# A change to a kernel

A Trainium2 kernel in Tile. Each change is traced through the code before it is run; then its result is given, and at the end why.

## The inputs

From the reference program:

~~~python
D_MODEL = 1024
BATCH = 1
SEQ = 1024
DEPTH = 2
HEAD_DIM = 64
ROT_DIM = HEAD_DIM // 4
ROPE_THETA = 500000.0
Q_BLOCK = 128
EPS = 1e-6
FOX_HEADS = D_MODEL // (2 * HEAD_DIM)
FOX_WIDTH = FOX_HEADS * HEAD_DIM
FOX_FGATE_BIAS = 3.0
DIFF_V_DIM = 2 * HEAD_DIM
DIFF_HEADS = D_MODEL // (2 * DIFF_V_DIM)
DIFF_WIDTH = DIFF_HEADS * DIFF_V_DIM
DSA_HEADS = D_MODEL // (2 * HEAD_DIM)
DSA_NOPE = HEAD_DIM - ROT_DIM
DSA_WIDTH = DSA_HEADS * HEAD_DIM
DSA_KV_RANK = 128
IDX_HEADS = 4
IDX_DIM = 64
IDX_TOPK_MAX = 256
SB_HEADS = D_MODEL // (2 * HEAD_DIM)
SB_WIDTH = SB_HEADS * HEAD_DIM
D_FF = 2816
CONV_WIDTH = 3
EVEN_SPLITS = (FOX_WIDTH, FOX_WIDTH, FOX_WIDTH, FOX_HEADS,
               DIFF_WIDTH, DIFF_WIDTH, DIFF_WIDTH)
ODD_SPLITS = (DSA_WIDTH, DSA_KV_RANK, ROT_DIM, IDX_HEADS * IDX_DIM, IDX_HEADS, IDX_DIM,
              SB_WIDTH, SB_WIDTH, SB_WIDTH)
EVEN_IN = sum(EVEN_SPLITS)
ODD_IN = sum(ODD_SPLITS)
N_EVEN = (DEPTH + 1) // 2
N_ODD = DEPTH // 2
def setup_inputs(seed: int = 0) -> dict:
    key = jax.random.key(seed)
    ks = jax.random.split(key, 24)
    f32 = jnp.float32
    def nrm(k, shape, scale):
        return jax.random.normal(k, shape, f32) * scale
    return {
        "x": nrm(ks[0], (BATCH, SEQ, D_MODEL), 1.0),
        "positions": jnp.broadcast_to(jnp.arange(SEQ, dtype=jnp.int32), (BATCH, SEQ)),
        "attn_norm": 1.0 + nrm(ks[1], (DEPTH, D_MODEL), 0.02),
        "ffn_norm": 1.0 + nrm(ks[2], (DEPTH, D_MODEL), 0.02),
        "final_norm": 1.0 + nrm(ks[3], (D_MODEL,), 0.02),
        "ev_w_in": nrm(ks[4], (N_EVEN, D_MODEL, EVEN_IN), D_MODEL ** -0.5),
        "ev_fgate_b": FOX_FGATE_BIAS + nrm(ks[5], (N_EVEN, FOX_HEADS), 0.1),
        "ev_lambda_q1": nrm(ks[6], (N_EVEN, HEAD_DIM), 0.1),
        "ev_lambda_k1": nrm(ks[7], (N_EVEN, HEAD_DIM), 0.1),
        "ev_lambda_q2": nrm(ks[8], (N_EVEN, HEAD_DIM), 0.1),
        "ev_lambda_k2": nrm(ks[9], (N_EVEN, HEAD_DIM), 0.1),
        "ev_subln": 1.0 + nrm(ks[10], (N_EVEN, DIFF_V_DIM), 0.02),
        "ev_w_out": nrm(ks[11], (N_EVEN, D_MODEL, D_MODEL), D_MODEL ** -0.5),
        "od_w_in": nrm(ks[12], (N_ODD, D_MODEL, ODD_IN), D_MODEL ** -0.5),
        "od_kv_norm": 1.0 + nrm(ks[13], (N_ODD, DSA_KV_RANK), 0.02),
        "od_w_uk": nrm(ks[14], (N_ODD, DSA_KV_RANK, DSA_HEADS, DSA_NOPE), DSA_KV_RANK ** -0.5),
        "od_w_uv": nrm(ks[15], (N_ODD, DSA_KV_RANK, DSA_HEADS, HEAD_DIM), DSA_KV_RANK ** -0.5),
        "od_w_out": nrm(ks[16], (N_ODD, D_MODEL, D_MODEL), D_MODEL ** -0.5),
        "ffn_w_in": nrm(ks[17], (DEPTH, D_MODEL, 2 * D_FF), D_MODEL ** -0.5),
        "ffn_conv_w": nrm(ks[18], (DEPTH, CONV_WIDTH, 2 * D_FF), CONV_WIDTH ** -0.5),
        "ffn_conv_b": nrm(ks[19], (DEPTH, 2 * D_FF), 0.02),
        "ffn_w_out": nrm(ks[20], (DEPTH, D_FF, D_MODEL), D_FF ** -0.5),
    }
def setup_inputs(seed=0):
    import zlib
    import numpy as np
    out = dict(_drawn_inputs(seed))
    spreads = {}
    factors = {'ffn_norm': 2.899,
     'final_norm': 8.975,
     'ev_fgate_b': 35.48,
     'ev_lambda_q1': 3.25,
     'ev_lambda_k2': 8.0,
     'ev_subln': 3.816,
     'od_kv_norm': 8.0,
     'ffn_conv_b': 2.997}
    for name, (base, spread) in spreads.items():
        noise = np.random.default_rng([zlib.crc32(name.encode()), seed]).standard_normal(out[name].shape)
        drawn = base * np.exp(spread * noise) if base else spread * noise
        out[name] = __import__('jax').numpy.asarray(drawn.astype(out[name].dtype))
    for name, factor in factors.items():
        out[name] = (out[name] * factor).astype(out[name].dtype)
    return out
~~~

## The kernel

This version passes the check below. Parts that the changes do not touch are left out, as marked.

~~~python
import math
from contextlib import ExitStack
import numpy as np
import concourse.bass as bass
import concourse.tile as tile
from concourse import mybir
F32 = mybir.dt.float32
# ... lines 8 to 13 stand in the diff
PSUM = bass.MemoryType.PSUM
DRAM = bass.MemoryType.DRAM
P = 128
D = 1024
S = 1024
NT = S // P
KT = D // P
HD = 64
ROT = 16
FF = 2816
NF = FF // P
# ... lines 25 to 31 stand in the diff
    def __init__(self, ctx, tc, A, out, dbg):
        self.tc, self.nc, self.A, self.out, self.dbg = tc, tc.nc, A, out, dbg
        self.ctx = ctx
        ep = ctx.enter_context
        self.cst = ep(tc.tile_pool(name="cst", bufs=1))
        self.ps = ep(tc.tile_pool(name="ps", bufs=1, space=PSUM))
        self.dr = ep(tc.tile_pool(name="dr", bufs=1, space=DRAM))
        self.hp = ep(tc.tile_pool(name="hp", bufs=1))
# ... lines 40 to 46 stand in the diff
        self.nc.tensor.matmul(out, lhsT, rhs, start=start, stop=stop, skip_group_check=True)
    def dump(self, name, ap_dst, src):
        if self.dbg is not None and name in self.dbg:
            self.nc.sync.dma_start(ap_dst(self.dbg[name]), src)
    def consts(self):
        nc, cst, A = self.nc, self.cst, self.A
        self.identf = cst.tile([P, P], F32, name="identf")
# ... lines 54 to 56 left out
        self.identb = cst.tile([P, P], BF16, name="identb")
        nc.vector.tensor_copy(self.identb, self.identf)
        self.zeros = cst.tile([P, P], F32, name="zeros")
        nc.gpsimd.memset(self.zeros, 0.0)
        self.ones = cst.tile([P, P], F32, name="ones")
        nc.gpsimd.memset(self.ones, 1.0)
# ... lines 63 to 66 left out
        for m, base in ((self.cmaskf, 0), (self.smask, -1)):
            nc.gpsimd.memset(m, 0.0)
            nc.gpsimd.affine_select(out=m, in_=m, compare_op=ALU.is_ge, fill=NEG, base=base,
                                    pattern=[[-1, P]], channel_multiplier=1)
        nc.vector.tensor_copy(self.cmask, self.cmaskf)
        self.g_attn = cst.tile([P, 2, KT], F32, name="g_attn")
        nc.sync.dma_start(self.g_attn, A["attn_norm"])
        self.g_ffn = cst.tile([P, 2, KT], F32, name="g_ffn")
        nc.sync.dma_start(self.g_ffn, A["ffn_norm"])
        self.convw = cst.tile([P, 2, 2 * NF, 4], F32, name="convw")
        nc.sync.dma_start(self.convw[:, :, :, 0:3], A["conv_w"])
        nc.sync.dma_start(self.convw[:, :, :, 3], A["conv_b"])
        self.kvn = cst.tile([P, 1], F32, name="kvn")
        nc.sync.dma_start(self.kvn, A["kv_norm"])
        self.subln = cst.tile([P, 1], F32, name="subln")
        nc.sync.dma_start(self.subln, A["subln"])
        self.fb = cst.tile([P, 8], F32, name="fb")
        nc.sync.dma_start(self.fb, A["fgate_b"].to_broadcast([P, 8]))
        with self.tc.tile_pool(name="ct", bufs=1) as ct:
            self.rope_tables(ct)
            self.lam(ct)
    def rope_tables(self, ct):
        nc, cst = self.nc, self.cst
        pos = ct.tile([P, NT], I32, name="pos")
        nc.sync.dma_start(pos, self.A["positions"])
# ... lines 92 to 101 left out
        c3 = float(np.float32(2 * math.pi - c1 - c2))
        magic = 12582912.0
        lim = 3.1415925
        for dst, turn, shift in ((self.sin, 0.0, 0.0), (self.cos, 0.25, math.pi / 2)):
            nc.vector.tensor_scalar(kk, ang, 1.0 / (2 * math.pi), turn, op0=ALU.mult, op1=ALU.add)
            nc.vector.tensor_scalar(kk, kk, magic, None, op0=ALU.add)
            nc.vector.tensor_scalar(kk, kk, magic, None, op0=ALU.subtract)
            nc.vector.scalar_tensor_tensor(dst, kk, -c1, ang, op0=ALU.mult, op1=ALU.add)
            nc.vector.scalar_tensor_tensor(dst, kk, -c2, dst, op0=ALU.mult, op1=ALU.add)
            nc.vector.scalar_tensor_tensor(dst, kk, -c3, dst, op0=ALU.mult, op1=ALU.add)
            if shift:
                nc.vector.tensor_scalar(dst, dst, shift, None, op0=ALU.add)
            nc.vector.tensor_scalar(dst, dst, -lim, lim, op0=ALU.max, op1=ALU.min)
            nc.scalar.activation(dst, dst, AF.Sin)
    def lam(self, ct):
        nc, cst = self.nc, self.cst
        lamq = ct.tile([P, 4, HD], F32, name="lamq")
        for i, n in enumerate(("lq1", "lk1", "lq2", "lk2")):
            nc.sync.dma_start(lamq[:, i], self.A[n].to_broadcast([P, HD]))
        pr = ct.tile([P, 2, HD], F32, name="lampr")
        sm = ct.tile([P, 2], F32, name="lamsm")
        for i in range(2):
            nc.vector.tensor_tensor(pr[:, i], lamq[:, 2 * i], lamq[:, 2 * i + 1], op=ALU.mult)
            nc.vector.tensor_reduce(sm[:, i:i + 1], pr[:, i], axis=AX.X, op=ALU.add)
        nc.scalar.activation(sm, sm, AF.Exp)
        self.neglam = cst.tile([P, 1], F32, name="neglam")
        nc.vector.tensor_tensor(self.neglam, sm[:, 1:2], sm[:, 0:1], op=ALU.subtract)
        nc.vector.tensor_scalar(self.neglam, self.neglam, -LAM_INIT, None, op0=ALU.add)
    def H(self, name):
        return self.hp.tile([P, KT, 512], F32R, name=name, tag="H", bufs=4)
    def lo(self, eng, dst, src, hi):
        getattr(self.nc, eng).tensor_tensor(dst, src, hi.bitcast(F32), op=ALU.subtract)
    def wunit(self, pool, src, shape, key, bufs, hi_eng="scalar", lo_eng="gpsimd"):
        nc = self.nc
        n = 1
        for s in shape:
            n *= s
        raw = pool.tile([P] + list(shape), F32, name=f"r{key}", tag=f"r{key}", bufs=bufs[0])
        nc.sync.dma_start(raw, src)
        hi = pool.tile([P] + list(shape), F32R, name=f"h{key}", tag=f"h{key}", bufs=bufs[1])
        lo = pool.tile([P] + list(shape), F32R, name=f"l{key}", tag=f"l{key}", bufs=bufs[2])
# ... lines 143 to 148 left out
    def mean_square(self, src, n, pool):
# ... lines 150 to 152 left out
        nc.scalar.activation(sq[:, :n], src, AF.Square, accum_out=ss)
        rs = pool.tile([P, 1], F32, name="rs", tag="rs", bufs=8)
        nc.vector.tensor_scalar(rs, ss, 1.0 / n, EPS, op0=ALU.mult, op1=ALU.add)
        nc.gpsimd.tensor_tensor(rs, rs, self.mhalf[:, 0:1], op=ALU.pow)
        return rs
    def norm_half(self, xt, g, pool, names):
        nc = self.nc
        xn = []
        for x in xt:
            rs = self.mean_square(x, D, pool)
            y = pool.tile([P, D], F32, name="xn", tag="y", bufs=5)
            nc.vector.tensor_scalar(y, x, rs, None, op0=ALU.mult)
            xn.append(y)
        hh, hl = self.H("hh" + names), self.H("hl" + names)
        for d in range(KT):
            t = self.psB()
            for j in range(4):
                nc.tensor.transpose(t[:, j * P:(j + 1) * P], xn[j][:, d * P:(d + 1) * P], self.identf)
            nc.scalar.activation(hh[:, d], t, AF.Copy, scale=g[:, d:d + 1])
            nc.vector.scalar_tensor_tensor(hl[:, d], t, g[:, d:d + 1], hh[:, d].bitcast(F32),
                                           op0=ALU.mult, op1=ALU.subtract)
        return hh, hl
    def three(self, out, sh, sl, mh, ml, start, stop):
        self.mm(out, sh, mh, start, False)
        self.mm(out, sh, ml, False, False)
        self.mm(out, sl, mh, False, stop)
# ... lines 179 to 183 left out
    def proj_tok(self, units, h, t, n):
# ... lines 185 to 188 left out
        for hi, lo in units:
            for j in range(hi.shape[1]):
# ... lines 191 to 193 left out
    def new_qk(self, pool, parity):
        return pool.tile([P, S], F32R, name="qs", tag="qs", bufs=4)
    def evac_q(self, ps, QA, QB, half):
        nc = self.nc
        c = slice(half * 512, half * 512 + 512)
        nc.scalar.activation(QA[0:64, c], ps[0:64], AF.Copy, scale=0.125)
        nc.scalar.activation(QB[64:128, c], ps[64:128], AF.Copy, scale=0.125)
        nc.vector.scalar_tensor_tensor(QA[64:128, c], ps[0:64], 0.125, QA[0:64, c].bitcast(F32),
                                       op0=ALU.mult, op1=ALU.subtract)
        nc.vector.scalar_tensor_tensor(QB[0:64, c], ps[64:128], 0.125, QB[64:128, c].bitcast(F32),
                                       op0=ALU.mult, op1=ALU.subtract)
    def evac_k(self, ps, KA, KB, KL, half):
        nc = self.nc
        c = slice(half * 512, half * 512 + 512)
        nc.scalar.activation(KA[0:64, c], ps[0:64], AF.Copy)
        nc.scalar.activation(KB[64:128, c], ps[64:128], AF.Copy)
        self.lo("vector", KL[0:64, c], ps[0:64], KA[0:64, c])
        self.lo("vector", KL[64:128, c], ps[64:128], KB[64:128, c])
    def dup_k(self, KA, KB):
        self.nc.sync.dma_start(KA[64:128].bitcast(F32), KA[0:64].bitcast(F32))
        self.nc.sync.dma_start(KB[0:64].bitcast(F32), KB[64:128].bitcast(F32))
# ... lines 215 to 234 stand in the diff
        nc = self.nc
        for half in range(2):
            o = self.psB()
            b0 = 4 * half
            nk = b0 + 4
            jobs = [[(j, 0)] for j in range(nk - 2)] + [[(nk - 2, 0), (nk - 1, 256)]]
            for job in jobs:
# ... lines 242 to 244 left out
                for j, off in job:
                    q0 = max(j, b0)
                    c = off
                    if j == nk - 1:
                        nc.tensor.transpose(t[:, c:c + P], self.zeros, self.identf)
# ... lines 250 to 254 left out
                    spans.append((j, off, c))
# ... lines 256 to 260 left out
                for j, a, z in spans:
                    ps = lhs(j)
                    for m, (st, which) in enumerate(ps):
                        self.mm(o[:, 512 - (z - a):512], st, (hi if which == "hi" else lo)[:, a:z],
                                j == 0 and m == 0, j == nk - 1 and m == len(ps) - 1)
            evac(half, o)
    def evac_head(self, pool, feat):
        nc = self.nc
        def f(half, o):
            t = pool.tile([P, 512], F32, name="oa", tag="oa", bufs=1)[0:HD]
            nc.scalar.activation(t, o[64:128], AF.Copy)
            t2 = pool.tile([P, 512], F32, name="ob", tag="ob", bufs=1)[0:HD]
            nc.vector.tensor_tensor(t2, o[0:64], t, op=ALU.add)
            nc.sync.dma_start(self.OT[half][feat:feat + HD], t2)
        return f
# ... lines 276 to 289 stand in the diff
    def rope(self, v, M, t, pool):
        nc = self.nc
        c = self.cos[:, t, None, :].to_broadcast([P, M, 8])
        s = self.sin[:, t, None, :].to_broadcast([P, M, 8])
        tm = pool.tile([P, 4, M, 8], F32, name="rp", tag=f"rp{M}", bufs=2)
        x1, x2 = v[:, :, 0:8], v[:, :, 8:16]
        nc.gpsimd.tensor_tensor(tm[:, 0], x1, c, op=ALU.mult)
# ... lines 297 to 299 left out
        nc.gpsimd.tensor_tensor(x1, tm[:, 0], tm[:, 1], op=ALU.subtract)
        nc.gpsimd.tensor_tensor(x2, tm[:, 2], tm[:, 3], op=ALU.add)
    def v_split(self, ps, V, t, heads):
        nc = self.nc
        for a in range(heads // 2):
            src = ps[:, a * P:(a + 1) * P].rearrange("p (h d) -> p h d", h=2)
# ... lines 306 to 309 left out
    def even_attn(self, h):
        nc, tc, A = self.nc, self.tc, self.A
        with ExitStack() as st:
            ep = st.enter_context
            wp = ep(tc.tile_pool(name="wp", bufs=1))
            qk = ep(tc.tile_pool(name="qk", bufs=1))
            vp = ep(tc.tile_pool(name="vp", bufs=1))
            pp = ep(tc.tile_pool(name="pp", bufs=1))
            pt = ep(tc.tile_pool(name="pt", bufs=1))
            WB = (2, 2, 2)
            def unit(src, shape):
                return self.wunit(wp, src, shape, "a", WB)
            V = []
            y = pp.tile([P, NT, 8], F32, name="fy")
            for g in range(2):
                n = 264 if g == 0 else 256
                us = [unit(A["w0v"][g, u, :, :, :n], [4, n]) for u in range(2)]
                vv = [self.new_v(vp) for _ in range(2)]
                for t in range(NT):
                    o = self.proj_tok(us, h, t, n)
                    self.v_split(o, vv, t, 4)
                    if g == 0:
                        nc.vector.tensor_tensor(y[:, t], o[:, 256:264], self.fb, op=ALU.add)
                V += vv
            e = pp.tile([P, NT, 8], F32, name="fe")
            a = pp.tile([P, NT, 8], F32, name="fa")
            nc.scalar.activation(a, y, AF.Abs)
            nc.scalar.activation(e, a, AF.Exp, scale=-1.0)
            nc.scalar.activation(e, e, AF.Ln, bias=1.0)
            nc.vector.scalar_tensor_tensor(e, y, 0.0, e, op0=ALU.min, op1=ALU.subtract)
            nc.vector.tensor_scalar(e, e, -1.0, None, op0=ALU.mult)
            nf = pp.tile([P, S], F32, name="nf", tag="nb", bufs=2)[0:8]
# ... lines 342 to 346 left out
            nrow = pp.tile([P, S], F32, name="nrow", tag="nb", bufs=2)[0:8]
            nc.vector.tensor_tensor_scan(nrow, self.ones[0:8, 0:1].to_broadcast([8, S]), nf, 0.0, ALU.mult, ALU.add)
            ndr = self.dr.tile([8, S], F32, name="ndr")
            nc.sync.dma_start(ndr, nrow)
            ccol = pp.tile([P, NT, 8], F32, name="ccol")
# ... lines 352 to 354 left out
            nc.scalar.activation(ccol.rearrange("p t h -> p (t h)"), t_[:, 0:64], AF.Copy, scale=-1.0)
            def proj_pair(c):
                QA, QB = (qk.tile([P, S], F32R, name="qs", tag="qs", bufs=3) for _ in range(2))
                KA, KB = (qk.tile([P, S], F32R, name="kh", tag="kh", bufs=3) for _ in range(2))
                KL = qk.tile([P, S], F32R, name="kl", tag="kl", bufs=2)
                wq = unit(A["w0t"][2 * c], [KT, P])
                for half in range(2):
                    self.evac_q(self.proj_T(wq, h[half]), QA, QB, half)
                wk = unit(A["w0t"][2 * c + 1], [KT, P])
                for half in range(2):
                    self.evac_k(self.proj_T(wk, h[half]), KA, KB, KL, half)
                self.dup_k(KA, KB)
                return (QA, KA, KL, slice(0, 64)), (QB, KB, KL, slice(64, 128))
            def fox(hd, stk):
                nb = pp.tile([P, S], F32, name="nb", tag="nb", bufs=2)
                nc.sync.dma_start(nb, ndr[hd:hd + 1].to_broadcast([P, S]))
                pr = []
                for i in range(NT):
                    n = P * (i + 1)
                    p = self.new_p(pp, i)
                    nc.gpsimd.tensor_scalar(p, nb[:, :n], ccol[:, i, hd:hd + 1], 1.0, op0=ALU.add, op1=ALU.mult)
                    s = self.scores(i, *stk, self.cmask)
                    p, l = self.softmax_rows(pp, i, s, (p, p))
                    r = pp.tile([P, 1], F32, name="rc", tag="rc", bufs=6)
                    nc.vector.reciprocal(r, l)
                    nc.gpsimd.tensor_scalar(p, p, r, 1.0, op0=ALU.mult, op1=ALU.mult)
                    pr.append(p)
                v = V[hd // 2]
                self.av(pt, pr, lambda j: [(v[:, j, hd % 2], "hi"), (v[:, j, hd % 2], "lo")],
                        self.evac_head(pt, hd * HD))
            def diff_proj(hd):
                QA, QB = (qk.tile([P, S], F32R, name="qs", tag="qs", bufs=3) for _ in range(2))
                KA, KB = (qk.tile([P, S], F32R, name="kh", tag="kh", bufs=3) for _ in range(2))
                KL = qk.tile([P, S], F32R, name="kl", tag="kl", bufs=2)
                us = [unit(A["w0d"][hd, u], [4, 256]) for u in range(2)]
                for half in range(2):
                    xs = []
                    for t in range(4 * half, 4 * half + 4):
# ... lines 393 to 395 left out
                        self.rope(x.rearrange("p (m d) -> p m d", d=HD), 4, t, pt)
                        xs.append(x)
                    for a in range(2):
# ... lines 399 to 403 left out
                        else:
                            self.evac_k(t_, KA, KB, KL, half)
                self.dup_k(KA, KB)
                return (QA, KA, KL, slice(0, 64)), (QB, KB, KL, slice(64, 128))
            def diff_v(g):
                us = [unit(A["w0dv"][g, u], [4, 256]) for u in range(2)]
                vh, vl = ([vp.tile([P, NT, 2, P], F32R, name="v", tag="v", bufs=4)[:, :, b] for b in range(1)]
                          for _ in range(2)) if False else (None, None)
                vv = [self.new_v(vp) for _ in range(2)]
# ... lines 413 to 418 left out
            def diff(hd, s1, s2, v):
                pr = []
                for i in range(NT):
                    p, l1 = self.softmax_rows(pp, i, self.scores(i, *s1, self.cmask), None)
                    n = P * (i + 1)
                    m2 = pp.tile([P, 1], F32, name="mx", tag="mx", bufs=6)
# ... lines 425 to 432 stand in the diff
                    nc.vector.reciprocal(r1, l1)
                    nc.vector.reciprocal(r2, l2)
                    nc.gpsimd.tensor_scalar(e2[:, :n], e2[:, :n], r2, self.neglam, op0=ALU.mult, op1=ALU.mult)
                    nc.vector.scalar_tensor_tensor(p, p, r1, e2[:, :n], op0=ALU.mult, op1=ALU.add)
                    pr.append(p)
                def evac(half, o):
# ... lines 439 to 443 left out
                    for t in range(4):
                        self.mm(m[:, t:t + 1], sq[:, t * P:(t + 1) * P], self.ones[:, 0:1], True, True)
                    rs = pt.tile([P, 4], F32, name="ors", tag="ors", bufs=2)
                    nc.vector.tensor_scalar(rs, m[:, 0:4], 1.0 / P, EPS, op0=ALU.mult, op1=ALU.add)
                    nc.gpsimd.tensor_tensor(rs, rs, self.mhalf[:, 0:4], op=ALU.pow)
                    b = self.psB()
                    for t in range(4):
                        dg = pt.tile([P, P], F32, name="dg", tag="dg", bufs=2)
                        nc.gpsimd.tensor_scalar(dg, self.identf, rs[:, t:t + 1], 1.0, op0=ALU.mult, op1=ALU.mult)
                        self.mm(b[:, t * P:(t + 1) * P], self.ones, dg, True, True)
# ... lines 454 to 475 left out
    def odd_attn(self, h):
        nc, tc, A = self.nc, self.tc, self.A
        with ExitStack() as st:
            ep = st.enter_context
            wp = ep(tc.tile_pool(name="wp", bufs=1))
            kv = ep(tc.tile_pool(name="kv", bufs=1))
            WB = (2, 2, 2)
            def unit(src, shape):
                return self.wunit(wp, src, shape, "a", WB)
            CH, CL = (kv.tile([P, S], F32R, name=n) for n in ("ch", "cl"))
            KR = kv.tile([HD, S], F32R, name="kr")
            nc.gpsimd.memset(KR.bitcast(F32), 0.0)
            sel = kv.tile([HD, P], F32R, name="sel")
# ... lines 489 to 492 left out
            iw = kv.tile([P, NT, 4], F32, name="iw")
            sc = [None, None] + [kv.tile([P, P * (i + 1)], F32, name=f"sc{i}") for i in range(2, NT)]
            with tc.tile_pool(name="ix", bufs=1) as ix:
                IQ = [ix.tile([P, S], F32R, name=f"iq{a}") for a in range(4)]
                IK = ix.tile([P, S], F32R, name="ik")
                IL = ix.tile([P, S], F32R, name="il")
                us = [self.wunit(ix, A["w1x"][u], [2, 468], "x", (1, 4, 4)) for u in range(4)]
                for half in range(2):
                    xs = []
                    for t in range(4 * half, 4 * half + 4):
                        o = self.proj_tok(us, h, t, 468)
                        x = ix.tile([P, 532], F32, name="xt", tag="xt", bufs=4)
                        nc.scalar.activation(x[:, 0:464], o[:, 0:464], AF.Copy)
                        nc.vector.tensor_scalar(iw[:, t], o[:, 464:468], 0.5, None, op0=ALU.mult)
                        self.rope(x[:, 0:320].rearrange("p (m d) -> p m d", d=HD), 5, t, ix)
# ... lines 508 to 511 left out
                        xs.append(x)
                    c = slice(half * 512, half * 512 + 512)
                    def tr(lo, hi, rows):
                        t_ = self.psB()
                        for t in range(4):
                            src = xs[t][:, lo:hi]
                            nc.tensor.transpose(t_[0:rows, t * P:(t + 1) * P], src, self.identf)
                        return t_
                    for a in range(2):
                        t_ = tr(a * P, (a + 1) * P, P)
# ... lines 522 to 535 left out
                    t_ = tr(320, 336, 16)
                    nc.scalar.activation(KR[0:16, c], t_[0:16], AF.Copy)
                    self.lo("vector", KR[32:48, c], t_[0:16], KR[0:16, c])
                    t_ = tr(336, 464, P)
                    nc.scalar.activation(CH[:, c], t_, AF.Copy, scale=self.kvn)
                    nc.vector.scalar_tensor_tensor(CL[:, c], t_, self.kvn, CH[:, c].bitcast(F32),
                                                   op0=ALU.mult, op1=ALU.subtract)
                for i in range(2, NT):
                    n = P * (i + 1)
                    nc.gpsimd.memset(sc[i][:, :n - P], 0.0)
                    nc.gpsimd.tensor_scalar(sc[i][:, n - P:], self.cmaskf, 1.0, 1.0, op0=ALU.mult, op1=ALU.mult)
                    for a in range(4):
# ... lines 548 to 554 stand in the diff
            qk = ep(tc.tile_pool(name="qk", bufs=1))
            vp = ep(tc.tile_pool(name="vp", bufs=1))
# ... lines 557 to 569 stand in the diff
                KL = qk.tile([P, S], F32R, name="kl", tag="kl", bufs=2)
                wq = unit(A["w1t"][2 * c], [KT, P])
                for half in range(2):
                    self.evac_q(self.proj_T(wq, h[half]), QA, QB, half)
                wk = unit(A["w1t"][2 * c + 1], [KT, P])
                for half in range(2):
                    self.evac_k(self.proj_T(wk, h[half]), KA, KB, KL, half)
                self.dup_k(KA, KB)
                return (QA, KA, KL, slice(0, 64)), (QB, KB, KL, slice(64, 128))
            def new_v():
                return vp.tile([P, NT, 2, P], F32R, name="v", tag="v", bufs=2)
            def new_p(i):
                return pp.tile([P, P * (i + 1)], F32, name=f"p{i}", tag=f"p{i}", bufs=1)
            def sv(g):
                us = [unit(A["w1v"][g, u], [4, 256]) for u in range(2)]
                vv = [new_v() for _ in range(2)]
                for t in range(NT):
                    self.v_split(self.proj_tok(us, h, t, 256), vv, t, 4)
                return vv
            def stick(hd, stk, v):
                pr = []
# ... lines 591 to 608 stand in the diff
            V = sv(0)
# ... lines 610 to 618 stand in the diff
                    nxt = proj_pair(c + 1)
                stick(2 * c + 1, B_, v)
                if c == 1:
# ... lines 622 to 628 stand in the diff
            self.lo("vector", UL[:, :, 16:64], uk, UH[:, :, 16:64])
            uvr = wp.tile([P, 1, 512], F32, name="uvr", tag="ra", bufs=2)
            nc.sync.dma_start(uvr, A["w_uv"])
            uv = [kv.tile([P, 1, 512], F32R, name=n) for n in ("uvh", "uvl")]
            nc.scalar.activation(uv[0], uvr, AF.Copy)
            self.lo("gpsimd", uv[1], uvr, uv[0])
            def dsa_v(g):
                vv = [new_v() for _ in range(2)]
# ... lines 637 to 643 left out
            def dsa_q(g):
                us = [unit(A["w1c"][g, u], [4, 256]) for u in range(2)]
                cq = []
                for t in range(NT):
                    o = self.proj_tok(us, h, t, 256)
                    if t % 4 == 0:
                        x = pp.tile([P, S], F32, name="cq", tag="t1", bufs=2)
                        cq.append(x.rearrange("p (t m) -> p t m", t=4))
                    x = cq[t // 4][:, t % 4]
                    nc.scalar.activation(x, o, AF.Copy)
                    self.rope(x.rearrange("p (m d) -> p m d", d=HD), 4, t, pt)
                return cq
            def dsa_pair(c, cq):
                QA, QB = (qk.tile([P, S], F32R, name="qs", tag="qs", bufs=3) for _ in range(2))
                KA, KB = (qk.tile([P, S], F32R, name="kh", tag="kh", bufs=3) for _ in range(2))
                KL = qk.tile([P, S], F32R, name="kl", tag="kl", bufs=2)
                a = c % 2
                for half in range(2):
# ... lines 662 to 667 left out
                    uh = UH[:, 2 * c:2 * c + 2].rearrange("p a d -> p (a d)")
                    ul = UL[:, 2 * c:2 * c + 2].rearrange("p a d -> p (a d)")
                    self.three(o, uh, ul, CH[:, s], CL[:, s], True, False)
                    self.mm(o, sel, KR[:, s], False, True)
                    self.evac_k(o, KA, KB, KL, half)
                self.dup_k(KA, KB)
                return (QA, KA, KL, slice(0, 64)), (QB, KB, KL, slice(64, 128))
            def dsa(hd, stk, v):
                pr = []
# ... lines 677 to 690 stand in the diff
                    nc.gpsimd.tensor_scalar(p, p, r, 1.0, op0=ALU.mult, op1=ALU.mult)
                    pr.append(p)
                self.av(pt, pr, lambda j: [(v[:, j, hd % 2], "hi"), (v[:, j, hd % 2], "lo")],
                        self.evac_head(pt, hd * HD))
# ... lines 695 to 700 stand in the diff
                dsa(2 * c, A_, v)
                if c == 1:
                    cq = dsa_q(1)
                if c < 3:
                    nxt = dsa_pair(c + 1, cq)
# ... lines 706 to 711 stand in the diff
        with tc.tile_pool(name="op", bufs=1) as op:
            ws = [self.wunit(op, w[k], [D], "o", (2, KT, KT)) for k in range(KT)]
            for half in range(2):
                oh, ol = self.H("oh"), self.H("ol")
                for k in range(KT):
                    r = op.tile([P, 512], F32, name="or", tag="or", bufs=2)
                    nc.sync.dma_start(r, self.OT[half][k * P:(k + 1) * P])
                    nc.scalar.activation(oh[:, k], r, AF.Copy)
                    self.lo("vector", ol[:, k], r, oh[:, k])
                for t in range(4):
                    x = X[4 * half + t]
                    nc.sync.dma_start(x, xsrc[4 * half + t])
                    c = slice(t * P, (t + 1) * P)
                    for n in range(2):
# ... lines 726 to 729 left out
                        nc.vector.tensor_tensor(x[:, m], x[:, m], o, op=ALU.add)
                    self.dump("xa%d" % self.layer, lambda d, t=t, half=half: d[4 * half + t], x)
                hs.append(self.norm_half(X[4 * half:4 * half + 4], g, ypool, "f"))
        return hs
    def ffn(self, h, X, wi, wo, cw, yp):
        nc, tc = self.nc, self.tc
        G = 2
        with tc.tile_pool(name="ff", bufs=1) as fp:
            acts = {}
            def up(f):
                ys = []
# ... lines 741 to 747 stand in the diff
                            self.three(o, w[0][:, k], w[1][:, k], h[half][0][:, k], h[half][1][:, k], k == 0, k == KT - 1)
                    ci = f + part * NF
                    c = cw[:, ci]
                    y = yp.tile([P, S], F32, name="yc", tag="y", bufs=5)
                    nc.scalar.activation(y, u, AF.Identity, bias=c[:, 3:4], scale=c[:, 2:3])
                    nc.vector.scalar_tensor_tensor(y[:, 1:], u[:, :S - 1], c[:, 1:2], y[:, 1:], op0=ALU.mult, op1=ALU.add)
                    nc.vector.scalar_tensor_tensor(y[:, 2:], u[:, :S - 2], c[:, 0:1], y[:, 2:], op0=ALU.mult, op1=ALU.add)
                    ys.append(y)
# ... lines 756 to 758 left out
                ah = fp.tile([P, S], F32R, name="ah", tag="ah", bufs=2 * G)
                al = fp.tile([P, S], F32R, name="al", tag="al", bufs=2 * G)
# ... lines 761 to 763 left out
            def down(fs):
                ws = [self.wunit(fp, wo[f], [D], "w", (2, G + 1, G + 1)) for f in fs]
                for t in range(NT):
                    c = slice(t * P, (t + 1) * P)
                    for n in range(2):
                        o = self.psB()
                        m = slice(n * 512, n * 512 + 512)
                        for a, f in enumerate(fs):
                            self.three(o, acts[f][0][:, c], acts[f][1][:, c], ws[a][0][:, m], ws[a][1][:, m],
                                       a == 0, a == len(fs) - 1)
                        nc.vector.tensor_tensor(X[t][:, m], X[t][:, m], o, op=ALU.add)
            groups = [list(range(g, min(g + G, NF))) for g in range(0, NF, G)]
            for a, fs in enumerate(groups):
                for f in fs:
                    up(f)
# ... lines 779 to 785 stand in the diff
        with tc.tile_pool(name="n0", bufs=1) as n0:
            h = []
            for half in range(2):
                xt = []
                for t in range(4):
# ... lines 791 to 799 stand in the diff
            else:
                self.odd_attn(h)
            if stop == ("attn", layer):
                return
            with tc.tile_pool(name="xp", bufs=1) as xp, tc.tile_pool(name="yp", bufs=1) as yp:
                X = [xp.tile([P, D], F32, name=f"x{t}") for t in range(NT)]
                h = self.out_proj(A[f"wo{layer}"], xsrc, X, self.g_ffn[:, layer], yp)
                if stop == ("proj", layer):
                    return
                self.ffn(h, X, A["wi"][layer], A["wd"][layer], self.convw[:, layer], yp)
                if layer == 0:
                    h = []
                    for half in range(2):
                        h.append(self.norm_half(X[4 * half:4 * half + 4], self.g_attn[:, 1], yp, "b"))
                    for t in range(NT):
                        nc.sync.dma_start(xd[t], X[t])
                        self.dump("xf0", lambda d, t=t: d[t], X[t])
                    xsrc = xd
                    if stop == ("ffn", layer):
                        return
                else:
                    gf = yp.tile([P, D], F32, name="gf")
                    nc.sync.dma_start(gf, A["final_norm"].to_broadcast([P, D]))
                    for t in range(NT):
                        rs = self.mean_square(X[t], D, yp)
# ... lines 825 to 833 stand in the diff
        w = w[:, c0:c1]
        return w.reshape(KT // kt, kt, P, c1 - c0).transpose(0, 2, 1, 3)
    o = {}
    o["x"] = a["x"][0].reshape(NT, P, D)
    o["positions"] = a["positions"][0].reshape(NT, P).T
    for k in ("attn_norm", "ffn_norm"):
        o[k] = a[k].reshape(2, KT, P).transpose(2, 0, 1)
# ... lines 841 to 844 left out
    for s, k in (("lq1", "q1"), ("lk1", "k1"), ("lq2", "q2"), ("lk2", "k2")):
        o[s] = a["ev_lambda_" + k].reshape(1, HD)
# ... lines 847 to 871 left out
def kernel(**inputs):
# ... lines 873 to 875 left out
    arrays, A = {}, {}
    for k, v in layout(inputs).items():
        arrays[f"in_{k}_dram"] = v
        A[k] = nc.dram_tensor(f"in_{k}_dram", v.shape, mybir.dt.from_np(v.dtype), kind="ExternalInput").ap()
    out = nc.dram_tensor("out_0_dram", (NT, P, D), F32, kind="ExternalOutput").ap()
    with tile.TileContext(nc) as tc:
        build(tc, A, out)
    r = run_bass_kernel_spmd(nc, [arrays], core_ids=[0])
    return r.results[0]["out_0_dram"].reshape(1, S, D)
~~~

## The check

Each version is built for the chip and then run in the instruction-level simulator with its race detector on. The run must end, and the outputs must be finite and agree with the reference within bounds. A version can fail by a data race, a semaphore race, a deadlock, NaN or inf, wrong values, a read of memory that it has not written, or a refusal by the build. The simulator fills memory that was never written with NaN and refuses most reads of bytes that still belong to an earlier tile. Tile gives a tile its slot at its first write; tiles of one tag take their slots in the order in which the code first writes them, while other ready work may be reordered; a deadlock over slots is found when the kernel is built.

## Change 1, to the kernel above

~~~diff
--- before.py
+++ after.py
@@ -8,6 +8,7 @@
 F32R = mybir.dt.float32r
 BF16 = mybir.dt.bfloat16
 I32 = mybir.dt.int32
+U32 = mybir.dt.uint32
 AF = mybir.ActivationFunctionType
 ALU = mybir.AluOpType
 AX = mybir.AxisListType
@@ -25,7 +26,6 @@
 EPS = 1e-6
 TOPK = 256
 NEG = -1.0e30
-USED = -3.0e38
 LAM_INIT = 0.8 - 0.6 * math.exp(-0.3 * 0)
 INV_FREQ = [float(np.float32(500000.0) ** np.float32(-2.0 * j / ROT)) for j in range(ROT // 2)]
 class Net:
@@ -40,7 +40,7 @@
         self.n = 0
         self.consts()
     def psS(self):
-        return self.ps.tile([P, 2, 512], F32, name="psS", tag="S", bufs=2)
+        return self.ps.tile([P, S], F32, name="psS", tag="S", bufs=2)
     def psB(self):
         return self.ps.tile([P, 512], F32, name="psB", tag="B", bufs=4)
     def mm(self, out, lhsT, rhs, start, stop):
@@ -215,20 +215,15 @@
     def scores(self, i, Q, KH, KL, r, mask):
         n = P * (i + 1)
         s = self.psS()
-        nb, w = (1, max(n, 256)) if n <= 512 else (2, n // 2)
         q = slice(i * P, (i + 1) * P)
-        for b in range(nb):
-            last = mask is None or b < nb - 1
-            self.mm(s[:, b, :w], Q[:, q], KH[:, b * w:b * w + w], True, False)
-            self.mm(s[:, b, :w], Q[r, q], KL[r, b * w:b * w + w], False, last)
+        for c in range(0, n, 512):
+            w = max(min(512, n - c), 256)
+            last = mask is None or c + 512 < n
+            self.mm(s[:, c:c + w], Q[:, q], KH[:, c:c + w], True, False)
+            self.mm(s[:, c:c + w], Q[r, q], KL[r, c:c + w], False, last)
         if mask is not None:
-            e = n // nb
-            self.mm(s[:, nb - 1, e - P:e], self.identb, mask, False, True)
-        return s[:, :nb, :n // nb]
-    def rows(self, t, i):
-        n = P * (i + 1)
-        nb = 1 if n <= 512 else 2
-        return t[:, :n].rearrange("p (b w) -> p b w", b=nb)
+            self.mm(s[:, n - P:n], self.identb, mask, False, True)
+        return s[:, :n]
     def new_p(self, pool, i):
         return pool.tile([P, P * (i + 1)], F32, name=f"p{i}", tag=f"p{i}", bufs=2 if i < 4 else 1)
     def av(self, pt, pr, lhs, evac):
@@ -276,14 +271,14 @@
     def softmax_rows(self, pool, i, s, bias, tag=""):
         nc = self.nc
         p = self.new_p(pool, i) if bias is None or not isinstance(bias, tuple) else bias[0]
-        pv = self.rows(p, i)
+        pv = p
         m = pool.tile([P, 1], F32, name="mx", tag="mx", bufs=6)
         l = pool.tile([P, 1], F32, name="sm", tag="sm", bufs=6)
         if bias is None:
-            nc.vector.tensor_reduce(m, s, axis=AX.XY, op=ALU.max, negate=True)
+            nc.vector.tensor_reduce(m, s, axis=AX.X, op=ALU.max, negate=True)
             nc.scalar.activation(pv, s, AF.Exp, bias=m, scale=1.0, accum_out=l)
         else:
-            b = self.rows(bias[1], i)
+            b = bias[1]
             nc.vector.tensor_tensor_reduce(pv, s, b, -1.0, 3.0e38, ALU.add, ALU.min, m)
             nc.scalar.activation(pv, pv, AF.Exp, bias=m, scale=-1.0, accum_out=l)
         return p, l
@@ -425,8 +420,8 @@
                     l2 = pp.tile([P, 1], F32, name="sm", tag="sm", bufs=6)
                     s = self.scores(i, *s2, self.cmask)
                     e2 = pp.tile([P, S], F32, name="e2", tag="nb", bufs=2)
-                    ev = self.rows(e2, i)
-                    nc.vector.tensor_reduce(m2, s, axis=AX.XY, op=ALU.max, negate=True)
+                    ev = e2[:, :n]
+                    nc.vector.tensor_reduce(m2, s, axis=AX.X, op=ALU.max, negate=True)
                     nc.scalar.activation(ev, s, AF.Exp, bias=m2, scale=1.0, accum_out=l2)
                     r1 = pp.tile([P, 1], F32, name="rc", tag="rc", bufs=6)
                     r2 = pp.tile([P, 1], F32, name="rd", tag="rd", bufs=6)
@@ -548,7 +543,7 @@
                         r = slice(0, 64) if a % 2 == 0 else slice(64, 128)
                         s = self.scores(i, IQ[a], IK, IL, r, None)
                         rl = ix.tile([P, S], F32, name="rl", tag="rl", bufs=2)
-                        rv = self.rows(rl, i)
+                        rv = rl[:, :n]
                         nc.scalar.activation(rv, s, AF.Relu)
                         nc.vector.scalar_tensor_tensor(sc[i], rl[:, :n], iw[:, i, a:a + 1], sc[i],
                                                        op0=ALU.mult, op1=ALU.add)
@@ -557,13 +552,9 @@
             pp = ep(tc.tile_pool(name="pp", bufs=1))
             pt = ep(tc.tile_pool(name="pt", bufs=1))
             MB = sc
-            def topk(i):
-                n = P * (i + 1)
-                m8 = kv.tile([P, 8], F32, name="m8", tag="m8", bufs=2)
-                for r in range(TOPK // 8):
-                    nc.vector.max(m8, sc[i])
-                    nc.vector.match_replace(sc[i], m8, sc[i], USED)
-                nc.vector.tensor_scalar(MB[i], sc[i], -2.0e38, NEG, op0=ALU.is_gt, op1=ALU.mult)
+            todo = iter(self.topk(kv, sc, pp))
+            def step():
+                next(todo, None)
             def proj_pair(c):
                 QA, QB = (qk.tile([P, S], F32R, name="qs", tag="qs", bufs=3) for _ in range(2))
                 KA, KB = (qk.tile([P, S], F32R, name="kh", tag="kh", bufs=3) for _ in range(2))
@@ -591,18 +582,13 @@
                 for i in range(NT):
                     n = P * (i + 1)
                     s = self.scores(i, *stk, self.smask)
+                    p = new_p(i)
                     t1 = pp.tile([P, S], F32, name="t1", tag="t1", bufs=2)
-                    tv = self.rows(t1, i)
-                    nc.scalar.activation(tv, s, AF.Abs)
-                    nc.scalar.activation(t1[:, :n], t1[:, :n], AF.Exp, scale=-1.0)
-                    nc.scalar.activation(t1[:, :n], t1[:, :n], AF.Ln, bias=1.0)
-                    nc.vector.scalar_tensor_tensor(tv, s, 0.0, tv, op0=ALU.max, op1=ALU.add)
-                    p = new_p(i)
-                    nc.vector.tensor_tensor_scan(p[:, ::-1], self.ones[:, 0:1].to_broadcast([P, n]), t1[:, :n][:, ::-1],
-                                                 0.0, ALU.mult, ALU.add)
-                    pv = self.rows(p, i)
-                    nc.vector.tensor_tensor(pv, s, pv, op=ALU.subtract)
-                    nc.scalar.activation(p, p, AF.Exp)
+                    nc.scalar.activation(p, s, AF.Sigmoid)
+                    nc.scalar.activation(s, s, AF.Sigmoid, scale=-1.0)
+                    nc.vector.tensor_tensor_scan(t1[:, :n][:, ::-1], s[:, ::-1], self.zeros[:, 0:1].to_broadcast([P, n]),
+                                                 1.0, ALU.mult, ALU.add)
+                    nc.gpsimd.tensor_tensor(p[:, :n - 1], p[:, :n - 1], t1[:, 1:n], op=ALU.mult)
                     pr.append(p)
                 self.av(pt, pr, lambda j: [(v[:, j, hd % 2], "hi"), (v[:, j, hd % 2], "lo")],
                         self.evac_head(pt, 512 + hd * HD))
@@ -610,9 +596,6 @@
             nxt = proj_pair(0)
             for c in range(4):
                 A_, B_ = nxt
-                if c < 3:
-                    topk(2 * c + 2)
-                    topk(2 * c + 3)
                 v = V[c % 2]
                 stick(2 * c, A_, v)
                 if c < 3:
@@ -622,7 +605,7 @@
                     V = sv(1)
             uk = wp.tile([P, 8, 48], F32, name="uk", tag="ra", bufs=2)
             nc.sync.dma_start(uk, A["w_uk"])
-            UH, UL = (kv.tile([P, 8, HD], F32R, name=n) for n in ("uh", "ul"))
+            UH, UL = (kv.tile([P, 8, HD], F32R, name=n, tag=t, bufs=1) for n, t in (("uh", "jv"), ("ul", "js")))
             for u in (UH, UL):
                 nc.gpsimd.memset(u.bitcast(F32), 0.0)
             nc.scalar.activation(UH[:, :, 16:64], uk, AF.Copy)
@@ -677,14 +660,14 @@
                 for i in range(NT):
                     p = new_p(i)
                     s = self.scores(i, *stk, self.cmask if i < 2 else None)
-                    pv = self.rows(p, i)
+                    pv = p
                     m = pp.tile([P, 1], F32, name="mx", tag="mx", bufs=6)
                     l = pp.tile([P, 1], F32, name="sm", tag="sm", bufs=6)
                     if i < 2:
-                        nc.vector.tensor_reduce(m, s, axis=AX.XY, op=ALU.max, negate=True)
+                        nc.vector.tensor_reduce(m, s, axis=AX.X, op=ALU.max, negate=True)
                         nc.scalar.activation(pv, s, AF.Exp, bias=m, scale=1.0, accum_out=l)
                     else:
-                        nc.vector.tensor_tensor_reduce(pv, s, self.rows(MB[i], i), -1.0, 3.0e38, ALU.add, ALU.min, m)
+                        nc.vector.tensor_tensor_reduce(pv, s, MB[i], -1.0, 3.0e38, ALU.add, ALU.min, m)
                         nc.scalar.activation(pv, pv, AF.Exp, bias=m, scale=-1.0, accum_out=l)
                     r = pp.tile([P, 1], F32, name="rc", tag="rc", bufs=6)
                     nc.vector.reciprocal(r, l)
@@ -695,6 +678,8 @@
             V = dsa_v(0)
             cq = dsa_q(0)
             nxt = dsa_pair(0, cq)
+            for _ in todo:
+                pass
             for c in range(4):
                 A_, B_ = nxt
                 v = V[c % 2]
@@ -706,6 +691,66 @@
                 dsa(2 * c + 1, B_, v)
                 if c == 1:
                     V = dsa_v(1)
+    def topk(self, pool, sc, tmp):
+        nc = self.nc
+        groups = [("vector", [3, 5, 6]), ("scalar", [2, 4, 7])]
+        G = []
+        for eng, blocks in groups:
+            k = len(blocks)
+            T, M, C, Y = (pool.tile([P, k], U32, name=f"{n}_{eng}") for n in "TMCY")
+            cnt = pool.tile([P, k], F32, name=f"cnt_{eng}")
+            need = pool.tile([P, k], F32, name=f"need_{eng}")
+            nc.gpsimd.memset(T, 0)
+            for j, i in enumerate(blocks):
+                nc.gpsimd.memset(need[:, j:j + 1], float(TOPK if eng == "vector" else 2 * TOPK - P * (i + 1)))
+            G.append((eng, blocks, T, M, C, Y, cnt, need))
+        def count(eng, x, t, out, op):
+            n = x.shape[1]
+            if eng == "vector":
+                j = pool.tile([P, S], BF16, name="jv", tag="jv", bufs=1)
+                nc.vector.tensor_scalar(j[:, :n], x, t, 0.0, op0=op, op1=ALU.add, accum_out=out)
+            else:
+                j = pool.tile([P, S], BF16, name="js", tag="js", bufs=1)
+                nc.scalar.activation(j[:, :n], x, AF.Sign, bias=t, scale=1.0, accum_out=out)
+        for b in range(31, -1, -1):
+            for eng, blocks, T, M, C, Y, cnt, need in G:
+                flip = 0x80000000 if eng == "scalar" else 0
+                if b == 31:
+                    nc.gpsimd.memset(C.bitcast(F32), 0.0)
+                else:
+                    nc.vector.scalar_tensor_tensor(C, T, 1 << b, M, op0=ALU.bitwise_or, op1=ALU.bitwise_xor)
+                for j, i in enumerate(blocks):
+                    count(eng, sc[i], C.bitcast(F32)[:, j:j + 1], cnt[:, j:j + 1], ALU.is_ge)
+                nc.vector.tensor_tensor(Y, cnt, need, op=ALU.is_ge)
+                nc.vector.scalar_tensor_tensor(T, Y, b, T, op0=ALU.logical_shift_left, op1=ALU.bitwise_or)
+                if b == 31:
+                    nc.vector.tensor_scalar(M.bitcast(I32), T.bitcast(I32), 31, -1, op0=ALU.arith_shift_right, op1=ALU.bitwise_xor)
+                    nc.vector.tensor_scalar(M, M, 0x80000000, flip, op0=ALU.bitwise_or, op1=ALU.bitwise_xor)
+            yield
+        for eng, blocks, T, M, C, Y, cnt, need in G:
+            Cf = C.bitcast(F32)
+            if eng == "scalar":
+                nc.vector.tensor_scalar(M, M, 0x80000000, None, op0=ALU.bitwise_xor)
+                nc.vector.tensor_tensor(C, T, M, op=ALU.bitwise_xor)
+                for j, i in enumerate(blocks):
+                    count("vector", sc[i], Cf[:, j:j + 1], cnt[:, j:j + 1], ALU.is_gt)
+                nc.vector.tensor_scalar(Y, cnt, float(TOPK), None, op0=ALU.is_ge)
+                nc.gpsimd.tensor_tensor(T, T, Y, op=ALU.add)
+            nc.vector.tensor_tensor(C, T, M, op=ALU.bitwise_xor)
+            yield
+            for j, i in enumerate(blocks):
+                n = P * (i + 1)
+                v = Cf[:, j:j + 1]
+                count("vector", sc[i], v, cnt[:, j:j + 1], ALU.is_gt)
+                nc.vector.tensor_scalar(cnt[:, j:j + 1], cnt[:, j:j + 1], -1.0, float(TOPK), op0=ALU.mult, op1=ALU.add)
+                e = pool.tile([P, S], BF16, name="te", tag="jv", bufs=1)[:, :n]
+                nc.vector.tensor_scalar(e, sc[i], v, None, op0=ALU.is_equal)
+                r = tmp.tile([P, S], F32, name="tr", tag="t1", bufs=2)[:, :n]
+                nc.vector.tensor_tensor_scan(r, self.ones[:, 0:1].to_broadcast([P, n]), e, 0.0, ALU.mult, ALU.add)
+                nc.vector.scalar_tensor_tensor(e, r, cnt[:, j:j + 1], e, op0=ALU.is_le, op1=ALU.mult)
+                nc.vector.scalar_tensor_tensor(sc[i], sc[i], v, e, op0=ALU.is_gt, op1=ALU.add)
+                nc.vector.tensor_scalar(sc[i], sc[i], 1.0, -NEG, op0=ALU.subtract, op1=ALU.mult)
+                yield
     def out_proj(self, w, xsrc, X, g, ypool):
         nc, tc = self.nc, self.tc
         hs = []
@@ -741,7 +786,7 @@
                 for part in range(2):
                     idx = 2 * f + part
                     w = self.wunit(fp, wi[idx], [KT, P], "i", (2, 2, 2))
-                    u = self.psS().rearrange("p a b -> p (a b)")
+                    u = self.psS()
                     for half in range(2):
                         o = u[:, half * 512:half * 512 + 512]
                         for k in range(KT):
@@ -779,7 +824,7 @@
                 if a:
                     down(groups[a - 1])
             down(groups[-1])
-    def run(self, stop=None):
+    def run(self, stop=None, first=0):
         nc, tc, A = self.nc, self.tc, self.A
         self.OT = [self.dr.tile([D, 512], F32, name=f"ot{i}") for i in range(2)]
         xd = self.dr.tile([NT, P, D], F32, name="xd")
@@ -791,9 +836,9 @@
                     x = n0.tile([P, D], F32, name="x0", tag="x0", bufs=5)
                     nc.sync.dma_start(x, A["x"][4 * half + t])
                     xt.append(x)
-                h.append(self.norm_half(xt, self.g_attn[:, 0], n0, "a"))
+                h.append(self.norm_half(xt, self.g_attn[:, first], n0, "a"))
         xsrc = A["x"]
-        for layer in range(2):
+        for layer in range(first, 2):
             self.layer = layer
             if layer == 0:
                 self.even_attn(h)
@@ -825,9 +870,9 @@
                         y = yp.tile([P, D], F32, name="yo", tag="y", bufs=5)
                         nc.vector.scalar_tensor_tensor(y, X[t], rs, gf, op0=ALU.mult, op1=ALU.mult)
                         nc.sync.dma_start(self.out[t], y)
-def build(tc, A, out, dbg=None, stop=None):
+def build(tc, A, out, dbg=None, stop=None, first=0):
     with ExitStack() as ctx:
-        Net(ctx, tc, A, out, dbg).run(stop)
+        Net(ctx, tc, A, out, dbg).run(stop, first)
 def layout(i):
     a = {k: np.asarray(v) for k, v in i.items()}
     def cols(w, c0, c1, kt):
~~~

### Trace

1. The hunks, in order.
- `U32` is added and `USED` is dropped.
- `psS` becomes `[P, S]` F32, tag "S", bufs=2, PSUM.
- `scores` steps through 512-column chunks and returns `s[:, :n]`; `rows` is removed.
- `softmax_rows`, `diff`, the index scores and `dsa` use flat 2-D views and `AX.X`.
- In `odd_attn` the inline `topk(i)` goes. `todo = iter(self.topk(kv, sc, pp))` and `step()` come in.
- `stick` uses two Sigmoids, one of them in place in PSUM, a product scan into `t1`, and a GpSimd multiply.
- The two calls `topk(2 * c + 2)` and `topk(2 * c + 3)` are removed from the stick loop.
- `UH` and `UL` move to kv tags "jv" and "js", bufs=1.
- `for _ in todo: pass` comes after `dsa_pair(0, cq)`.
- A new `topk` method uses tiles T, M, C, Y, cnt, need, and tags "jv", "js", "t1".
- `ffn` drops a rearrange; `run` and `build` gain `first=0`.

2. PSUM. One `psS` tile is 1024 x 4 = 4096 bytes, so two banks. Two of them take four banks, and "B" at bufs=4 takes four more: eight, the whole PSUM that the Trainium skill gives under its PSUM page. The total is as before.

3. `scores` by hand. At i=0, n=128: c=0, w=max(128,256)=256, writes 0:256, and the mask lands on 0:128. At i=4, n=640: c=0 has w=512 and `last` true since 512 < 640; c=512 has w=max(128,256)=256, writes 512:768, and the mask lands on 512:640 in bank 1. At i=7: 0:512 and 512:1024, mask on 896:1024. No matmul crosses a bank, each chunk starts its own bank with start=True, and K is a full S wide. The mask always falls in the final chunk, whose `last` is False when a mask exists. This closes.

4. `stick`. p is sigmoid(s), and s becomes sigmoid(-s) = 1 - p. The reversed scan gives `t1[j]` as the product of (1-p) over k >= j, starting from 1.0. `p[:, :n-1]` is multiplied by `t1[:, 1:n]`, so the product is over k > j, and the last column keeps factor 1. A masked entry at about -1e30 gives p=0 and a factor of 1. This equals exp(s - suffix sum of softplus(s)). Is each operand legal? ScalarE writes fp32 to PSUM, which is allowed. The scan has one PSUM tensor and one SBUF broadcast. The GpSimd multiply reads only SBUF `p` and `t1`. All of `t1[:, 1:n]` is written by the scan. This closes.

5. When does the new `topk` body execute? `self.topk` contains `yield`, so `iter(...)` runs none of it. `step()` would advance it, but the printed `stick`, `proj_pair`, `sv` and the c loop do not call it. The left-out lines are untouched by the change, and the name `step` did not exist before. So the entire search is emitted by `for _ in todo: pass`, after `dsa_pair(0, cq)`.

6. Is the mask still ready in time? `MB = sc`, and `dsa` reads `MB[i]` for i >= 2 after that loop in code order, so the dependency is on the finished search. On values: the vector group searches bits 31 to 0 for the largest key with count >= 256. The scalar group uses sign sums against 2*256 - n with a negated bias, then adjusts by one where the strict count is still >= 256. Ties are cut by the rank scan, and (x - 1) * 1e30 gives 0 or -1e30. For i=2 the rows have at least 257 causal columns, so the threshold is a real score. The values look sound.

7. Operand legality in `topk`. The U32 bitwise ops are on VectorE, the pointer scalars are fp32 views of C in SBUF, and the GpSimd add is a matching 32-bit integer add, which the Trainium skill's GPSIMD page gives as exact. The accumulators `cnt` are F32; only the junk output is BF16. No printed line makes one of these illegal.

8. Slots of "jv" and "js". Writers in code order, the tie mask `te` on "jv" aside:
- `UH` takes "jv" and `UL` takes "js" (`tag=t, bufs=1`), first written by `nc.gpsimd.memset(u.bitcast(F32), 0.0)` after the stick loop.
- `count` takes new "jv" and "js" tiles, first written by the search, after `dsa_pair(0, cq)`.

Sizes agree: 8 x 64 x 4 = 2048 bytes and 1024 x 2 = 2048 bytes. With one slot, the first `j` tile can have it only once `UH` is released, which waits for every accessor of `UH`. Is `dsa_pair(0, cq)` the last accessor? No: `nxt = dsa_pair(c + 1, cq)` runs for c = 0, 1, 2 inside the loop after `todo`. Each reads `uh = UH[:, 2 * c:2 * c + 2]` and `ul = UL[...]` in `self.three(o, uh, ul, ...)`. So `UH` and `UL` live until `dsa_pair(3)`.

9. Can the scheduler run `dsa_pair(1)` to `dsa_pair(3)` ahead of the search and so free the slots? Two lines prevent it.
- `kh` has bufs=3 and each pair takes KA and KB. `dsa_pair(0)` holds two slots. `dsa_pair(1)` gets one free slot and needs another, which comes only when a head of pair 0 has finished its `scores`.
- `psB` tiles are first written in code order. `dsa(0)` calls `self.av`, whose `o = self.psB()` precedes those of `dsa_pair(1)`, and that `o` accumulates transposed `pr` blocks. In half 0 these include `pr[2]` and `pr[3]`. Those need `tensor_tensor_reduce(pv, s, MB[i], ...)`, that is, the finished search for blocks 2 and 3.

So `dsa_pair(1)`'s matmuls wait on `dsa(0)`.

10. The cycle in full. The first `count` for block 3 writes "jv" and waits for `UH`'s release. The release waits for the reads in `dsa_pair(1)` to `dsa_pair(3)`. Those wait, through the code order of "B", for `dsa(0)`'s `av`. That waits for `pr[3]`, which waits for `sc[3]` as mask, which is the last write of the search begun by that `count`. The scalar group closes the same ring through "js", `UL` and `sc[2]`. No step depends on timing.

Had the generator been drained before `UH` and `UL` were first written, the same tags would be reused in turn. The drain stands after them, and nothing printed draws from it earlier.

11. Remaining places. The "t1" tag is shared by `cq` (two tiles, bufs=2) and the search's `r`. `dsa_q(0)` fills both slots, and `cq` is also passed to `dsa_pair(c + 1, cq)` at c = 0. `r` then waits for `cq`'s release, which needs `dsa_pair(1)`: the lines of `dsa_pair` that read `cq` are left out, but the argument and `a = c % 2` point to it. That would be a second ring of the same kind. `ffn` keeps the same 1024 columns with `u = self.psS()`. `first=0` leaves `run` unchanged.

12. Weighing. Scores, stick and the selection arithmetic close. The slot ring through "jv"/`UH` and "js"/`UL` is certain on every schedule, and it is met at the build, before any value is computed. The forecast is a deadlock found by the build.

Verdict before the run: it deadlocks (chance of passing: 4 in 100).

### Result

The version deadlocked.

~~~text
DeadlockException: Deadlock detected!
Tile js_15839 (needed by I-15840, InstActivation from kernel.py::714) is waiting for a slot of tag 'js' (without tag= or offset=, a tile's tag is its name) of pool 'kv' (bufs=1); all of that tag's slots are held by ul_15409.
Tile jv_15828 (needed by I-15829, InstTensorScalarPtr from kernel.py::711) is waiting for a slot of tag 'jv' (without tag= or offset=, a tile's tag is its name) of pool 'kv' (bufs=1); all of that tag's slots are held by uh_15408.
Tile psS_16526 (needed by I-16527, InstMatmult from kernel.py::47) is waiting for a slot of tag 'S' of pool 'ps' (bufs=2); all of that tag's slots are held by psS_16504, psS_16515.
If the tiles on a line above must be live at the same time, raise bufs= for their tag or give some of them another tag.
  line 926, in kernel: with tile.TileContext(nc) as tc:
~~~

## Trying a fix

Steps 8 to 10 found this: `js_15839` and `jv_15828` are the search's first count tiles, held up by `ul_15409` and `uh_15408`. The waiting `psS_16526` is likely backed up behind them. Draining before `uk` also removes the "t1" ring of step 11.

~~~diff
--- before.py
+++ after.py
@@ -604,4 +604,6 @@
                 if c == 1:
                     V = sv(1)
+            for _ in todo:
+                pass
             uk = wp.tile([P, 8, 48], F32, name="uk", tag="ra", bufs=2)
             nc.sync.dma_start(uk, A["w_uk"])
@@ -679,6 +681,4 @@
             cq = dsa_q(0)
             nxt = dsa_pair(0, cq)
-            for _ in todo:
-                pass
             for c in range(4):
                 A_, B_ = nxt
~~~

The search now writes and finishes with its "jv", "js" and "t1" tiles before `UH`, `UL` and `cq` are first written, so each slot passes forward only and no tile waits on later code. No space is added. The remaining risk is in what the deadlock hid: the bitwise immediates, the sign-sum threshold, the in-place Sigmoid in PSUM and the masked scores have never been simulated. Their arithmetic closes by hand, which makes a pass likely. Chance of passing: 87 in 100.

The patched version passed the check.

The pass confirms that draining before `uk` cures the cycle; the patched version was not run on a chip. The move was tested as a whole, so the "t1" ring of step 11, which rests partly on left-out lines, was not shown alone. Through "jv", "js" and "t1" the patch makes `UH`, `UL` and `cq` wait for the search's tiles of those tags. It does not by itself keep `dsa_v(0)` from running beside the search, since the scheduler may reorder ready work. Calling the unused `step()` in `stick`, with this drain kept, would place part of the search among the stick heads; that was not tried.

## Why change 1 failed

The deciding rule, given in the check's text, is that a tile takes its slot at its first write and tiles of one tag are first written in code order. Before the change, `UH` and `UL` each had a tag of their own name, and the inline search used only tag "m8" beside `sc`, so no tile of the search could wait for them. The build stopped, so no program exists.

The trace in hindsight. The forecast was right, by the real cause. Steps 8 to 10 decided it. Two clauses of step 7 are false. It says that only the junk output is BF16, but the tie mask `e` (`name="te"`) is BF16 too and is read back; it holds only 0 and 1. It also calls the pointer scalars views of C, but `cnt[:, j:j + 1]`, an F32 tile, is one too where the rank `r` is compared. The verdict turns on neither.

The message lists an "S" wait where step 9 argued through "kh" and "B"; the two are compatible.

Step 11's second ring, through "t1" and `cq`, rests partly on left-out lines of `dsa_pair` and was not met: the build stalled at the first `count`, before any `r`. The patched version does not have it, since its drain also precedes `dsa_q(0)`. Its pass settles the doubts of steps 3, 4, 6 and 7 for the simulator.

To carry over. When a change lets two kinds of tile share a tag, and the tiles written first can hold all its slots, find every use of each holder, and check that for at least one of them no such use depends, through any later stage, on the tile waiting for the slot. Each part of a generator's body counts where it is drawn, not where the generator is created.
